# A change to a kernel

A Trainium2 kernel in raw Bass. Each change is traced through the code before it is run; then its result is given, and at the end why.

## The inputs

From the reference program:

~~~python
D_MODEL = 1024
BATCH = 1
SEQ = 512
DEPTH = 2
N_EVEN = (DEPTH + 1) // 2
N_ODD = DEPTH // 2
HEAD_DIM = 64
D_CONV_A = D_MODEL // 2
N_FOX_HEADS = (D_MODEL // 2) // HEAD_DIM
D_FOX = N_FOX_HEADS * HEAD_DIM
SHORT_CONV_WIDTH = 3
CONFORMER_CONV_WIDTH = 31
BLOCK_Q = 128
_FF_RAW = -(-8 * D_MODEL // 3)
D_FF = -(-_FF_RAW // 256) * 256
RMS_EPS = 1e-6
LN_EPS = 1e-5
OFF_GB = 0
OFF_GC = OFF_GB + D_CONV_A
OFF_XA = OFF_GC + D_CONV_A
OFF_Q = OFF_XA + D_CONV_A
OFF_K = OFF_Q + D_FOX
OFF_V = OFF_K + D_FOX
OFF_F = OFF_V + D_FOX
D_IN_EVEN = OFF_F + N_FOX_HEADS
N_A_LAYERS = DEPTH // 2
N_B_LAYERS = DEPTH - N_A_LAYERS
HG_EXPAND = 128
HG_HEADS = D_MODEL // HG_EXPAND
HG_DV = D_MODEL // HG_HEADS
HG_CHUNK = 32
ATT_HEAD_DIM = 64
ATT_Q_HEADS = D_MODEL // ATT_HEAD_DIM
ATT_KV_HEADS = 2
ATT_GROUP = ATT_Q_HEADS // ATT_KV_HEADS
WINDOW = 128
D_FF_2 = 2816
CONV_WIDTH = 3
EPS = 1e-6
F32 = jnp.float32
_drawn_inputs = setup_inputs
def setup_inputs(seed=0):
    out = dict(first_inputs(seed))
    for name, value in second_inputs(seed + 1).items():
        if name != "x":
            out[name + "_2"] = value
    return out
def setup_inputs(seed=0):
    import zlib
    import numpy as np
    out = dict(_drawn_inputs(seed))
    spreads = {}
    factors = {'b_pw1': 4.04,
     'ln_b': 4.315,
     'hg_norm_2': 6.962,
     'hg_lb_logits_2': 8.0,
     'hg_out_norm_2': 8.0,
     'kv_norm_2': 8.0,
     'attn_norm_2': 8.0,
     'attn_sinks_2': 8.0,
     'ffn_norm_2': 5.213,
     'ffn_conv_b_2': 8.0,
     'final_norm_2': 2.837}
    for name, (base, spread) in spreads.items():
        noise = np.random.default_rng([zlib.crc32(name.encode()), seed]).standard_normal(out[name].shape)
        drawn = base * np.exp(spread * noise) if base else spread * noise
        out[name] = __import__('jax').numpy.asarray(drawn.astype(out[name].dtype))
    for name, factor in factors.items():
        out[name] = (out[name] * factor).astype(out[name].dtype)
    return out
~~~

## The kernel

This version passes the check below. Parts that the changes do not touch are left out, as marked.

~~~python
from contextlib import ExitStack
import concourse.bass as bass
from concourse import mybir
F32 = mybir.dt.float32
F32R = mybir.dt.float32r
U32 = mybir.dt.uint32
ALU = mybir.AluOpType
ACT = mybir.ActivationFunctionType
AX_X = mybir.AxisListType.X
P = 128
T = 512
D = 1024
KC = D // P
TT = T // P
FF = 2816
FC = FF // P
FOX_HEADS, FOX_DIM = 8, 64
FOX_HALVES = (((0, (0, 3)), (1, (1, 2))), ((1, (1, 2)), (0, (3,))), ((0, (3,)), (1, (2,))), ((0, (3,)),))
HG_HEADS = 8
SWA_HEADS, SWA_DIM, WINDOW = 16, 64, 128
SHORT_TAPS, LONG_TAPS, FFN_TAPS = 3, 31, 3
RMS_EPS, LN_EPS = 1e-6, 1e-5
LOW_ROW = 32
NEVER = -1e30
LEVELS = (1, 2, 4, 8, 16, 32, 64)
FINE = 6
RING = 4
AHEAD = 3
HALF = FC // 2
PHASES = 4
SHIFTS = 16
CHANNELS = P // SHIFTS
GROUPS = P // CHANNELS
TAPS = SHIFTS - PHASES
STEPS = 3
COLS = T // PHASES
LEAD = 32
LAGS = SHIFTS // PHASES
REACH = COLS + (STEPS - 1) * TAPS // PHASES
LONG = REACH + LAGS - 1
# ... lines 41 to 48 stand in the diff
DVE_SLOTS = 2
HT = T // 2
PAIRS = KC // 2
SLOT_PARTS = (
    ("a_q", 4), ("a_k", 4), ("a_v", 4), ("a_conv", 12), ("a_out", 8), ("a_ffn_in", 2 * FC), ("a_ffn_out", FC),
    ("b_in", 16), ("b_out", 8), ("b_ffn_in", 2 * FC), ("b_ffn_out", FC),
    ("c_fq", 16), ("c_i", 8), ("c_g", 8), ("c_out", 8), ("c_ffn_in", 2 * FC), ("c_ffn_out", FC),
    ("d_kv", 2), ("d_q", 8), ("d_out", 8), ("d_ffn_in", 2 * FC), ("d_ffn_out", FC),
)
def starts(parts):
    at, out = 0, {}
    for name, n in parts:
        out[name] = at
        at += n
    return out, at
SLOT, N_SLOTS = starts(SLOT_PARTS)
VEC_PARTS = (
    ("mix_pre", 16), ("mix_post", 16), ("ffn_pre", 16), ("ffn_post", 16),
    ("w_forget", KC * FOX_HEADS), ("b_forget", 1), ("short_conv", SHORT_TAPS * 4),
    ("b_pw1", 16), ("w_dw", LONG_TAPS * KC), ("b_dw", KC), ("ln_g", KC), ("ln_b", KC), ("b_pw2", KC),
    ("hg_norm", KC), ("lb_logits", 2 * KC), ("hg_out_norm", 1), ("kv_norm", KC), ("attn_norm", KC),
    ("sinks", SWA_HEADS), ("ffn_norm_2", 2 * KC), ("ffn_conv_w", 2 * FFN_TAPS * FC), ("ffn_conv_b", 2 * FC),
    ("final_norm", KC),
)
VEC, N_VEC = starts(VEC_PARTS)
STATS = ("a_pre", "a_post", "a_fpre", "a_fpost", "b_pre", "b_post", "b_fpre", "b_fpost",
         "c_pre", "c_fpre", "d_pre", "d_fpre", "final")
DIRECT = ("c_head",)
# ... lines 77 to 101 left out
def conformer_order():
    items = []
    for c in range(KC):
        items.append(("slot", 2 * c))
        if c > CONV_LAG:
            items.append(("spread", c - CONV_LAG - 1))
        items += [("slot", 2 * c + 1), ("gated", c)]
        if c >= CONV_LAG:
            items.append(("conv", c - CONV_LAG))
    for c in range(KC - CONV_LAG, KC - 1):
        items += [("conv", c), ("spread", c - 1)]
    return items + [("spread", KC - 2), ("conv", KC - 1), ("spread", KC - 1)]
def build(nc, weights, vectors, squares, select_d, masks_d, x_t, out_t):
    with ExitStack() as ctx:
        def sb(name, shape, dt, where=ctx):
            return where.enter_context(nc.sbuf_tensor(name, shape, dt))
# ... lines 118 to 124 left out
        with ExitStack() as landing:
            raw = sb("raw", [P, RING, D], F32, landing)
        w_lo = sb("w_lo", [P, RING, D], F32R)
        w_hi = sb("w_hi", [P, RING, D], F32R)
        sq = sb("sq", [P, 2, T], F32)
        ut = sb("ut", [P, 2, T], F32)
        acc = sb("acc", [P, T], F32)
# ... lines 132 to 135 left out
        ones = sb("ones", [P, P], F32)
        small = sb("small", [P, 64], F32)
        shifted_gain = sb("shifted_gain", [P, KC], F32)
        rs_tok = sb("rs_tok", [P, TT], F32)
        eps = sb("eps", [P, 2], F32)
        with ExitStack() as fox:
            aq = sb("aq", [P, 4, 2, T], F32R, fox)
            ak_hi = sb("ak_hi", [P, 4, 2, T], F32R, fox)
            ak_lo = sb("ak_lo", [P, 4, 2, T], F32R, fox)
            av = sb("av", [P, TT, 512], F32, fox)
            az = sb("az", [P, T + SHORT_TAPS - 1], F32, fox)
            ap = sb("ap", [P, TT, T], F32, fox)
            with ExitStack() as early:
                wf_hi = sb("wf_hi", [P, KC, P // FOX_HEADS, FOX_HEADS], F32R, early)
                wf_lo = sb("wf_lo", [P, KC, P // FOX_HEADS, FOX_HEADS], F32R, early)
            apt = sb("apt", [P, TT, T], F32, fox)
            ac2 = sb("ac2", [P, T], F32R, fox)
            causal = sb("causal", [P, P], F32R, fox)
            ident_r = sb("ident_r", [P, P], F32R, fox)
            select = sb("select", [P, FOX_HEADS], F32R, fox)
            acat_hi = sb("acat_hi", [P, KC, T], F32R, fox)
            acat_lo = sb("acat_lo", [P, KC, T], F32R, fox)
        with ExitStack() as conf:
            by = sb("by", [P, KC, T], F32, conf)
            bshift = sb("bshift", [P, T], F32, conf)
            bsum = sb("bsum", [P, T], F32, conf)
            bmean = sb("bmean", [P, T], F32, conf)
            bvar = sb("bvar", [P, T], F32, conf)
            by_hi = sb("by_hi", [P, KC, T], F32R, conf)
            with ExitStack() as gated:
# ... lines 166 to 177 stand in the diff
                cq = sb("cq", [P, HG_HEADS, T], F32, qk)
                ck = sb("ck", [P, HG_HEADS, T], F32, qk)
            ccat_hi = sb("ccat_hi", [P, KC, T], F32R, hgrn)
            ccat_lo = sb("ccat_lo", [P, KC, T], F32R, hgrn)
            cf = sb("cf", [P, HG_HEADS, T], F32, hgrn)
            cv = sb("cv", [P, TT, D], F32, hgrn)
            cg = sb("cg", [P, KC, T], F32, hgrn)
            ca = sb("ca", [P, 4, T], F32, hgrn)
            ct1 = sb("ct1", [P, 4, T // 2], F32, hgrn)
            ct2 = sb("ct2", [P, 4, T // 4], F32, hgrn)
            rs_head = sb("rs_head", [P, T], F32, hgrn)
            cmask = sb("cmask", [P, len(LEVELS), T // 2], F32, hgrn)
        with ExitStack() as swa:
            dq = sb("dq", [P, 2, 2, T], F32R, swa)
            dk_hi = sb("dk_hi", [P, 2, T], F32R, swa)
            dk_lo = sb("dk_lo", [P, 2, 2, T], F32R, swa)
            dv = sb("dv", [P, TT, P], F32, swa)
            ds_ = sb("ds", [P, 2, TT, 2, 2 * WINDOW], F32, swa)
            dist = sb("dist", [P, 2 * WINDOW], F32, swa)
            dpt = sb("dpt", [P, TT, T], F32, swa)
            dcat_hi = sb("dcat_hi", [P, KC, T], F32R, swa)
            dcat_lo = sb("dcat_lo", [P, KC, T], F32R, swa)
        with ExitStack() as ffn:
            hid_hi = sb("hid_hi", [P, FC, T], F32R, ffn)
            hid_lo = sb("hid_lo", [P, FC, T], F32R, ffn)
            gconv = sb("gconv", [P, 2, T], F32, ffn)
        banks = ctx.enter_context(nc.psum_tensor("bank", [P, 8, T], F32))
        bank = [banks[:, i, :] for i in range(8)]
        STAT, TOK_STAT = bank[4], bank[5]
        agc, ay, ac = sq[:, 0, :], sq[:, 1, :], acc[0:FOX_HEADS, :]
        raw_landed = [sem(f"raw_landed{j}") for j in range(RING)]
        hi_ready, w_ready, slot_done = sem("hi_ready"), sem("w_ready"), sem("slot_done")
# ... lines 210 to 234 left out
        mask_step, y_kept, spread_full = sem("mask_step"), sem("y_kept"), sem("spread_full")
        bz_kept = sem("bz_kept")
        bz4_landed = [sem(f"bz4_landed{j}") for j in range(CONV_RING)]
        shift_full, shift_ready, b_sums, b_squares, mean_full, mean_ready, msq_ready, var_full, var_ready, xc_ready, yn_ready = (
            sem(n) for n in ("shift_full", "shift_ready", "b_sums", "b_squares", "mean_full", "mean_ready", "msq_ready",
                             "var_full", "var_ready", "xc_ready", "yn_ready"))
# ... lines 241 to 283 left out
        def ffn_full(eng, l, n):
# ... lines 285 to 287 left out
            else:
                eng.wait_ge(slot_done, SLOT[f"{l}_ffn_out"] + HALF * (half + 1))
            return bank[4 * (1 - half) + c]
        gated_dram = nc.dram_tensor("gated_dram", (CONV_RING, GROUPS, CHANNELS * PHASES, LONG), F32).ap()
        block = ctx.enter_context(nc.Block())
        @block.sync
        def _(sp):
# ... lines 295 to 308 left out
            sp.dma_start(ap[:, 0, 0:P], squares[:, P:2 * P]).then_inc(consts_landed, 16)
            sp.dma_start(select_raw, select_d).then_inc(consts_landed, 16)
            def loads(a, b):
                with sp.Fori(a // RING, b // RING) as i:
                    for j in range(RING):
                        sp.wait_ge(slot_done, RING * (i - 1) + j + 1)
                        sp.dma_start(raw[:, j, :], weights[bass.ds(RING * i + j, 1)].rearrange("o p n -> p (o n)"))\
                          .then_inc(raw_landed[j], 16)
            def load_next(s):
                sp.wait_ge(slot_done, s - RING + 1)
                load(s, s % RING, s)
            def load_taps():
                sp.wait_ge(taps_zeroed, 1)
                for i in range(SHIFTS):
                    a, r = i // PHASES, i % PHASES
                    k0, k1 = max(0, FIRST - i), min(WINDOW_TAPS, LONG_TAPS + FIRST - i)
                    tap = i + k0 - FIRST
                    of = vectors[:, VEC["w_dw"] + tap * KC:VEC["w_dw"] + (tap + k1 - k0) * KC].rearrange("(g c) n -> c g n", c=CHANNELS)
                    to = bwv[32 * a + r:32 * a + 32:PHASES, :, k0:k1, :].rearrange("c g k n -> c g (k n)")
                    sp.dma_start(to, of).then_inc(taps_landed, 16)
            def shift_gated(c):
                b = c % CONV_RING
                sp.wait_ge(bz_ready, c + 1)
                sp.dma_start(gated_dram[b].rearrange("g (c r) j -> (g c) r j", r=PHASES), bz[:, c % 2, :, :]).then_inc(bz_kept, 16)
                sp.wait_ge(bz_kept, 16 * (c + 1))
                if c >= CONV_RING:
                    sp.wait_ge(conv_full, TILES * (c - CONV_RING + 1))
                for a in range(LAGS):
# ... lines 337 to 346 stand in the diff
                shift_gated(c)
            last = first + RING + 2 * KC
            for s in range(last, last + -last % RING):
                load_next(s)
            loads(last + -last % RING, N_SLOTS - N_SLOTS % RING)
            for n in range(N_SLOTS - N_SLOTS % RING, N_SLOTS):
                load_next(n)
            for c in range(KC):
                if c in POOL_LAST:
                    sp.wait_ge(yp_ready, POOL_LAST.index(c) + 1)
                else:
                    sp.wait_ge(y_ready, DVE_LAST.index(c) + 1)
                sp.dma_start(out_t[:, c, :], m[:, c, :]).then_inc(y_stored, 16)
# ... lines 360 to 366 stand in the diff
                pool.wait_ge(scaled_out, c + 1)
                pool.tensor_tensor(m[:, c, :], m[:, c, :], rs[:, :], ALU.mult).then_inc(yp_ready, 1)
        @block.tensor
        def _(pe):
            def product(out, wh, wl, xh, xl, start, stop):
                pe.matmul(out, wh, xh, start=start, stop=False)
                pe.matmul(out, wh, xl, start=False, stop=False)
                return pe.matmul(out, wl, xh, start=False, stop=stop)
            def weight(part, j, k, n=P):
                return part[:, j, k * n:(k + 1) * n]
            def chunk(s, i, out, xh, xl, ready=None, ks=range(KC)):
                j = s % RING
                pe.wait_ge(w_ready, s + RING * i + 1)
                for k in ks:
                    if ready:
                        ready(k)
                    last = product(out, weight(w_hi, j, k), weight(w_lo, j, k), xh[:, k, :], xl[:, k, :],
                                   k == 0, k == KC - 1)
                if ks[-1] == KC - 1:
                    last.then_inc(slot_done, 1)
            def two_chunks(s, outs, xh, xl, ready, ready_hi=None):
                pe.wait_ge(w_ready, s + 2)
                for k in range(KC):
                    if k == 0 and ready_hi:
                        ready_hi()
                        for w in (w_hi, w_lo):
                            for e in range(2):
                                pe.matmul(outs[e][:, :], weight(w, (s + e) % RING, 0), xh[:, 0, :], start=w is w_hi, stop=False)
                        ready(0)
                        for e in range(2):
                            pe.matmul(outs[e][:, :], weight(w_hi, (s + e) % RING, 0), xl[:, 0, :], start=False, stop=False)
                        continue
                    ready(k)
                    for e in range(2):
                        j = (s + e) % RING
                        last = product(outs[e][:, :], weight(w_hi, j, k), weight(w_lo, j, k), xh[:, k, :], xl[:, k, :],
                                       k == 0, k == KC - 1)
                        if k == KC - 1:
                            last.then_inc(slot_done, 1)
            def token_major(s, banks, first, final, free=None):
                j = s % RING
                pe.wait_ge(w_ready, s + 1)
                for t in range(TT):
                    if free:
                        free(t)
                    for k in range(2):
                        xs = slice(t * P, (t + 1) * P)
                        kk = 2 * first + k
# ... lines 415 to 417 left out
                last.then_inc(slot_done, 1)
            def mean_square(name):
                if name == "final":
                    pe.wait_ge(acc_ready, ACC[name] + KC - 2)
                    pe.matmul(STAT[:, :], ones[:, :], acc[:, :], start=True, stop=False)
                    pe.wait_ge(sq_ready, SQ[name] + KC)
                    pe.matmul(STAT[:, :], ones[:, :], sq[:, (KC - 1) % 2, :], start=False, stop=True).then_inc(sum_full, 1)
                else:
                    pe.wait_ge(acc_ready, ACC[name] + KC - 1)
                    pe.matmul(STAT[:, :], ones[:, :], acc[:, :], start=True, stop=True).then_inc(sum_full, 1)
                if name in TOK:
                    for t in range(TT):
                        last = pe.matmul(TOK_STAT[:, t:t + 1], acc[:, t * P:(t + 1) * P], ones[:, 0:1], start=True, stop=True)
# ... lines 431 to 435 left out
            def half_chunk(s, half, out, xh, xl, ready=None, between=None):
                j = s % RING
# ... lines 438 to 446 left out
            def post_sums(stat, half):
                to = stat_bank(stat, half)[:, tokens(half)]
                pe.wait_ge(acc_ready, ACC[stat] + 3 + 4 * (half + 1))
                pe.matmul(to, ones[:, :], acc[:, tokens(half)], start=True, stop=True).then_inc(sum_full, 1)
            def halved_out(stat, part, xh, xl, ready, ready_hi=None):
# ... lines 452 to 459 left out
                for n in range(4):
                    half_chunk(s + 4 + n, 1, half_bank(stat, 1, n // 2)[:, tokens(n % 2)], xh, xl,
                               between=(lambda: post_sums(stat, 0)) if n == 1 else None).then_inc(slot_done, 1)
            def halved_in(stat, s):
                made, _, _, split = BOUNDARY[stat]
                for half in range(2):
                    for n in range(4):
# ... lines 467 to 471 left out
                        if half:
                            last.then_inc(slot_done, 1)
# ... lines 474 to 486 left out
            def feed_forward(l):
# ... lines 488 to 506 left out
                def back(half, n, i=0, first=False, final=False):
                    s = s1 + HALF * half + n
                    j = s % RING
                    pe.wait_ge(w_ready, s + RING * i + 1)
                    if half == 0:
                        pe.wait_ge(hid_ready, HID[l] + 2 * n + 2 * RING * i + 2)
                    for c in range(4):
                        for kk in range(2):
                            xs = [x[:, 2 * n + kk, :] if isinstance(i, int) else
                                  x[:, bass.ds(2 * RING * i + 2 * n + kk, 1), :].rearrange("p o t -> p (o t)")
                                  for x in (hid_hi, hid_lo)]
                            ws = [w[:, j, 512 * kk + P * c:512 * kk + P * (c + 1)] for w in (w_hi, w_lo)]
                            last = product(bank[4 * (1 - half) + c][:, :], *ws, *xs, first and kk == 0, final and kk == 1)
                        if final and c < 3:
                            last.then_inc(out_full, 1)
                    last.then_inc(slot_done, 1)
                def back_halved(n, halves, between=None):
                    s = s1 + HALF + n
                    j = s % RING
                    pe.wait_ge(w_ready, s + 1)
                    for c in range(4):
                        if between and c == 1:
                            between()
                        for kk in range(2):
                            ws = [w[:, j, 512 * kk + P * c:512 * kk + P * (c + 1)] for w in (w_hi, w_lo)]
                            for half in halves:
                                out = half_bank(f"{l}_fpost", half, c // 2)[:, tokens(c % 2)]
                                xh, xl = (x[:, 2 * n + kk, tokens(half)] for x in (hid_hi, hid_lo))
                                first, final = n == 0 and kk == 0 and c % 2 == 0, n == HALF - 1 and kk == 1
                                pe.matmul(out, ws[0], xh, start=first, stop=False, skip_group_check=True)
# ... lines 537 to 540 left out
                    if 1 in halves:
                        last.then_inc(slot_done, 1)
                for half in range(2):
# ... lines 544 to 553 left out
                    back(half, 0, first=True)
                    with pe.Fori(0, 2) as i:
                        for n in range(1, 1 + RING):
# ... lines 557 to 636 left out
            halved_in("a_fpost", SLOT["b_in"])
            def depthwise(c):
# ... lines 639 to 643 left out
                for i in range(GROUPS // TILES):
                    for q in range(STEPS):
                        at = q * TAPS // PHASES
                        for g in range(TILES):
                            last = pe.matmul(out[32 * g:32 * g + 32, i * COLS:(i + 1) * COLS], bw[:, b, TILES * i + g, q, :],
                                             bz4[:, b, TILES * i + g, at:at + COLS], start=(q == 0), stop=(q == STEPS - 1))
                            if q == STEPS - 1 and i == GROUPS // TILES - 1:
                                last.then_inc(conv_full, 1)
            def spread(c):
                pe.wait_ge(y_kept, c + 1)
                if c == 1:
                    pe.wait_ge(conv_made, 1)
                elif c > 1:
                    pe.wait_ge(xc_ready, c)
                for r in range(PHASES):
                    for i in range(GROUPS // TILES):
                        last = pe.matmul(bank[7][32 * i:32 * i + 32, r * COLS:(r + 1) * COLS], ident[:, PHASES - 1 - r::PHASES],
                                         ut[:, c % 2, i * COLS:(i + 1) * COLS], start=True, stop=True)
                        if r == PHASES - 1:
                            last.then_inc(spread_full, 1)
            for what, n in B_ITEMS:
                if what == "slot" and n >= 4:
                    pe.wait_ge(b_evac, n - 3)
                    chunk(SLOT["b_in"] + n, 0, bank[n % 4][:, :], u_hi, u_lo)
                    if n == 2 * CONV_LAG + 4:
                        pe.wait_ge(conv_made, 1)
                        pe.matmul(STAT[:, :], ones[:, :], by[:, 0, :], start=True, stop=True).then_inc(shift_full, 1)
                elif what == "conv":
                    depthwise(n)
                elif what == "spread":
                    spread(n)
            pe.wait_ge(shift_ready, 1)
            pe.wait_ge(b_sums, KC - 2)
            pe.matmul(STAT[:, :], ones[:, :], bsum[:, :], start=True, stop=False)
            pe.wait_ge(b_squares, KC - 2)
            pe.matmul(bank[7][:, :], ones[:, :], acc[:, :], start=True, stop=False)
            pe.wait_ge(xc_ready, KC)
            pe.matmul(STAT[:, :], ones[:, :], by[:, KC - 1, :], start=False, stop=True).then_inc(mean_full, 1)
            pe.wait_ge(sq_ready, SQ["b_var"] + KC)
            pe.matmul(bank[7][:, :], ones[:, :], sq[:, (KC - 1) % 2, :], start=False, stop=True).then_inc(var_full, 1)
            halved_out("b_post", "b_out", by_hi, by_lo, normed_input("b_ln"), high_input("b_ln"))
            feed_forward("b")
            halved_in("b_fpost", SLOT["c_fq"])
            for n in range(4, 16):
                pe.wait_ge(c_evac, n - 3)
                chunk(SLOT["c_fq"] + n, 0, bank[n % 4][:, :], u_hi, u_lo)
            def value_slot(n):
                def free(t):
                    if n == 0:
                        pe.wait_ge(c_evac, 2 * KC)
                    elif n == 4:
                        pe.wait_ge(i_evac, t + 1)
                token_major(SLOT["c_i"] + n, bank, n % 4, n % 4 == 3, free if n in (0, 4) else None)
            def gate_slot(n):
                if n < 2:
                    pe.wait_ge(co_evac, n + 1)
                else:
                    pe.wait_ge(g_evac, n - 1)
                chunk(SLOT["c_g"] + n, 0, bank[n % 2][:, :], u_hi, u_lo)
            def head_square(hd):
                pe.wait_ge(sq_ready, SQ["c_head"] + hd + 1)
                if hd < 4:
                    pe.wait_ge(co_evac, 4)
                    out = bank[2 + hd % 2]
                else:
                    pe.wait_ge(far_kept, 16)
                    out = bank[hd]
                if hd in (2, 3):
                    pe.wait_ge(rs_ln, RS["c_head"] + hd - 1)
                pe.matmul(out[:, :], ones[:, :], sq[:, hd % 2, :], start=True, stop=True).then_inc(sq_used, 1)
# ... lines 714 to 829 left out
            def window_values(c):
# ... lines 831 to 834 left out
                for n in range(TT):
                    pe.wait_ge(dpt_ready, 4 * c + n + 1)
                    first = 0 if n else 1
                    for kt in range(first, 2):
                        for e in range(2):
                            last = pe.matmul(o[64 * e:64 * e + 64, n * P:(n + 1) * P],
                                             dv[:, n - 1 + kt, 64 * kv:64 * kv + 64],
                                             dpt[:, n, (2 * kt + e) * P:(2 * kt + e + 1) * P],
                                             start=(kt == first), stop=(kt == 1))
# ... lines 844 to 878 left out
        def _(act):
            def log_table():
                act.preload_act_table_set("natural_log_exp_and_others")
            def high_part(s, i=0):
                j = s % RING
                act.wait_ge(raw_landed[j], 16 * i + 16 * (s // RING + 1))
                act.activation(w_hi[:, j, :], raw[:, j, :], ACT.Copy).then_inc(hi_ready, 1)
            def slot_over(s, i=0):
                act.wait_ge(slot_done, s + RING * i + 1)
                if s + AHEAD < N_SLOTS:
                    high_part(s + AHEAD, i)
            def square(name, c, src, bias=0.0):
# ... lines 891 to 895 left out
                act.activation(sq[:, c % 2, :], src, ACT.Square, bias=bias).then_inc(sq_ready, 1)
            def root(name, i=0, src=STAT, scale=1.0 / D, e=0, to=rs):
# ... lines 898 to 917 left out
            def first_slots(s, stat):
                for n in range(3):
                    slot_over(s + n)
# ... lines 921 to 924 left out
            def half_root(stat, half):
                n, t = RS[stat] + half, tokens(half)
                act.wait_ge(sum_full, SUM[stat] + half + 1)
                act.activation(rs[:, t], stat_bank(stat, half)[:, t], ACT.Ln, bias=eps[:, 0:1], scale=1.0 / D).then_inc(rs_ln, 1)
# ... lines 929 to 937 left out
            def keep_pair(stat, half, pair):
# ... lines 939 to 943 left out
                if stat == "b_post":
                    act.activation(sq[:, pair, 0:HT], src[:, 0:HT], ACT.Square, bias=col("b_pw2", n))
                    act.activation(sq[:, pair, HT:T], src[:, HT:T], ACT.Square, bias=col("b_pw2", n + 1)).then_inc(sq_ready, 1)
                else:
                    act.activation(sq[:, pair, :], src[:, :], ACT.Square).then_inc(sq_ready, 1)
# ... lines 949 to 956 left out
            def boundary(stat, last, s):
# ... lines 958 to 963 left out
                if "f" not in stat:
                    act.wait_ge(slot_done, s - 2)
# ... lines 966 to 974 left out
                act.wait_ge(slot_done, s)
# ... lines 976 to 982 left out
                slot_over(s + 1)
                root(split)
                slot_over(s + 2)
            def halved_out(stat, part):
                s = SLOT[part]
                for n in range(4):
                    act.wait_ge(slot_done, s + n + 1)
# ... lines 990 to 993 left out
            def feed_forward(l, second):
                s0, s1 = SLOT[f"{l}_ffn_in"], SLOT[f"{l}_ffn_out"]
                def pair(i, b, over=True):
                    j = 2 * i + b
                    if over:
                        slot_over(s0 + 2 * b, i)
# ... lines 1000 to 1008 left out
                    if over:
                        slot_over(s0 + 2 * b + 1, i)
# ... lines 1011 to 1013 left out
                slot_over(s0 + 3)
# ... lines 1015 to 1019 left out
            def way_back(l, half):
                s = SLOT[f"{l}_ffn_out"] + HALF * half
                with act.Fori(0, 2) as i:
                    for n in range(RING):
                        slot_over(s + n, i)
                for n in range(2 * RING, HALF - 1):
                    slot_over(s + n)
            def last_back(l, half):
                slot_over(SLOT[f"{l}_ffn_out"] + HALF * (half + 1) - 1)
            def halved_ffn_out(l):
# ... lines 1030 to 1034 left out
                for n in range(HALF - 4):
                    slot_over(s + HALF + n)
# ... lines 1037 to 1052 left out
            act.activation(ac2[:, :], ones[:, 0:1].to_broadcast([P, T]), ACT.Copy, scale=0.0).then_inc(zeroed, 1)
            first_slots(0, "a_pre")
            for n in range(8):
                if n >= 3:
                    slot_over(n)
# ... lines 1058 to 1071 left out
            slot_over(SLOT["a_v"])
# ... lines 1073 to 1075 left out
            for n in range(1, 4):
                slot_over(SLOT["a_v"] + n)
# ... lines 1078 to 1082 left out
            for hd in range(FOX_HEADS):
# ... lines 1084 to 1086 left out
                    after(act, pt_full, 4 * hd)
                    act.activation(ap[:, qb, 0:w], bank[4 + qb][:, 0:w], ACT.Exp, bias=nmax[:, i:i + 1],
                                   accum_out=rsum[:, i:i + 1]).then_inc(exp_ready, 1)
                def conv_over(n):
                    slot_over(SLOT["a_conv"] + n)
                    if n % 3 == 2:
                        high_of("a_gate", n // 3, acat_hi[:, n // 3, :])
                slots = range(hd * 12 // 8, (hd + 1) * 12 // 8)
                for n in slots[:-1]:
                    conv_over(n)
                for kt in range(TT):
                    act.wait_ge(pt_full, 4 * hd + kt + 1)
                    after(act, o_ready, 2 * hd)
                    act.activation(apt[:, kt, kt * P:T], bank[4 + kt][:, kt * P:T], ACT.Copy).then_inc(pt_ready, 1)
                conv_over(slots[-1])
                act.wait_ge(o_ready, 2 * hd + 2)
                to = acat_hi[rows_of(hd % 2), 4 + hd // 2, :].rearrange("p (b n) -> p b n", n=P)
                found = bank[3][:, :].rearrange("p (b n) -> p b n", n=P)
                for (_, dst), (r, src) in zip(halves_of(to), halves_of(found)):
                    act.activation(dst, src[r], ACT.Copy).then_inc(oh_ready, 1)
            log_table()
            halved_out("a_post", "a_out")
            feed_forward("a", None)
            halved_ffn_out("a")
            def square_made(c):
                act.wait_ge(xc_ready, c + 1)
                if c >= 2:
# ... lines 1114 to 1124 stand in the diff
                        square_made(KC - 2)
                    act.wait_ge(conv_full, TILES * (n + 1))
                    after(act, spread_full, TILES * (n - 1))
                    act.activation(ut[:, n % 2, :], bank[5 + n % 2][:, :], ACT.Copy).then_inc(y_kept, 1)
                elif what == "spread" and n == 0:
                    act.wait_ge(spread_full, TILES)
                    act.activation(by_phase(by[:, 0, :]), phase_bank(), ACT.Identity, bias=col("b_dw", 0)).then_inc(conv_made, 1)
                elif what == "spread" and n == 1:
                    act.wait_ge(shift_full, 1)
                    act.activation(bshift[:, :], STAT[:, :], ACT.Copy, scale=1.0 / P).then_inc(shift_ready, 1)
                elif what == "spread" and n < KC - 1:
                    square_made(n - 2)
            log_table()
            square_made(KC - 1)
            act.wait_ge(mean_full, 1)
            act.activation(bshift[:, :], STAT[:, :], ACT.Square, scale=1.0 / D).then_inc(msq_ready, 1)
            act.activation(bmean[:, :], STAT[:, :], ACT.Copy, scale=1.0 / D).then_inc(mean_ready, 1)
            act.wait_ge(var_ready, 1)
            root("b_var", src=bvar, scale=1.0, e=1)
            act.preload_act_table_set("silu_and_others")
            for c in range(KC):
                n, v = SPLIT["b_ln"] + c, VALUE["b_ln"] + c
                act.wait_ge(yn_ready, c + 1)
                act.wait_ge(u_ready, n - 1)
                for dst, done in ((by_hi[:, c, :], uh_ready), (ut[:, v % 2, :], ut_ready)):
                    act.activation(dst, by[:, c, :], ACT.Silu, bias=col("ln_b", c), scale=col("ln_g", c)).then_inc(done, 1)
            log_table()
# ... lines 1152 to 1159 left out
            for n in range(16):
                c = n // 2
                if 3 <= n < 15:
                    slot_over(SLOT["c_fq"] + n)
# ... lines 1164 to 1168 left out
            slot_over(SLOT["c_fq"] + 15)
            def value_over(n):
                if n % 4 < 3:
                    slot_over(SLOT["c_i"] + n)
                else:
                    half = slice(512 * (n // 4), 512 * (n // 4) + 512)
                    act.wait_ge(slot_done, SLOT["c_i"] + n + 1)
                    for t in range(TT):
                        act.activation(cv[:, t, half], bank[t][:, :], ACT.Copy, scale=rs_tok[:, t:t + 1]).then_inc(i_evac, 1)
                    slot_over(SLOT["c_i"] + n)
            def gate_over(n):
                slot_over(SLOT["c_g"] + n)
# ... lines 1181 to 1233 left out
            def add_over(l):
                for n in range(KC):
                    slot_over(SLOT[f"{l}_out"] + n)
# ... lines 1237 to 1246 left out
            slot_over(SLOT["d_kv"])
            act.wait_ge(slot_done, SLOT["d_kv"] + 2)
            scaled_input("d_q", "c_ffn")
            slot_over(SLOT["d_kv"] + 1)
# ... lines 1251 to 1272 left out
            slot_over(SLOT["d_q"])
            slot_over(SLOT["d_q"] + 1)
            window_exp(0)
            slot_over(SLOT["d_q"] + 2)
# ... lines 1277 to 1280 left out
            for c in range(KC):
# ... lines 1282 to 1290 left out
                if c + 3 < KC:
                    slot_over(SLOT["d_q"] + c + 3)
# ... lines 1293 to 1305 left out
        def _(dve):
            def low_part(s, i=0):
                j = s % RING
                dve.wait_ge(hi_ready, s + RING * i + 1)
# ... lines 1310 to 1324 left out
            def sum_squares(name, chunks=range(1, KC)):
                for c in chunks:
# ... lines 1327 to 1329 left out
                    dve.tensor_tensor(acc[:, :], sq[:, 0, :] if c == 1 else acc[:, :], sq[:, c % 2, :], ALU.add).then_inc(acc_ready, 1)
# ... lines 1331 to 1334 left out
            def add_pair(stat, half, pair):
                t = tokens(half)
                dve.wait_ge(sq_ready, SQ[stat] + 5 + 2 * half + pair)
                for i in range(2):
                    n = ACC[stat] + 3 + 4 * half + 2 * pair + i
                    dve.wait_ge(acc_ready, n if pair + i else ACC[stat] + 3)
                    dve.tensor_tensor(acc[:, t], acc[:, t], sq[:, pair, tokens(i)], ALU.add).then_inc(acc_ready, 1)
# ... lines 1342 to 1385 left out
            def add_out(l):
                for n in range(KC + 1):
                    if n < KC:
                        dve.wait_ge(slot_done, SLOT[f"{l}_out"] + n + 1)
# ... lines 1390 to 1410 left out
            def feed_forward(l, second):
# ... lines 1412 to 1414 left out
                def pair(i, b):
                    j = 2 * i + b
                    scaled = gconv if second is None else ut
                    dve.wait_ge(slot_done, s0 + 2 * j + 1)
# ... lines 1419 to 1435 left out
                    dve.wait_ge(slot_done, s0 + 2 * j + 2)
# ... lines 1437 to 1454 left out
            def way_back(l, half):
                s = SLOT[f"{l}_ffn_out"] + HALF * half
                with dve.Fori(0, 2) as i:
                    for n in range(RING):
                        low_over(s + n, i)
                for n in range(2 * RING, HALF - 1):
# ... lines 1461 to 1471 left out
            dve.memset(ones[:, :], 1.0).then_inc(consts_made, 1)
# ... lines 1473 to 1496 left out
            for n in range(8):
                dve.wait_ge(slot_done, n + 1)
# ... lines 1499 to 1507 left out
            for e in range(2):
                none = ones[rows_of(1 - e), 0:1].unsqueeze(2).to_broadcast([64, 4, T])
# ... lines 1510 to 1530 left out
            for hd in range(FOX_HEADS):
# ... lines 1532 to 1543 left out
                for n in range(hd * 12 // 8, (hd + 1) * 12 // 8):
                    c, kind = n // 3, n % 3
                    dve.wait_ge(slot_done, SLOT["a_conv"] + n + 1)
# ... lines 1547 to 1598 left out
            def sums(c):
                if c > 1:
                    dve.wait_ge(b_sums, c - 1)
                first = by[:, 0, :] if c == 1 else bsum[:, :]
                dve.tensor_tensor(bsum[:, :], first, by[:, c, :], ALU.add).then_inc(b_sums, 1)
            def squares_of(c):
                dve.wait_ge(sq_ready, SQ["b_var"] + c + 1)
                if c > 1:
                    dve.wait_ge(b_squares, c - 1)
                dve.tensor_tensor(acc[:, :], sq[:, 0, :] if c == 1 else acc[:, :], sq[:, c % 2, :], ALU.add).then_inc(b_squares, 1)
            def shifted(c):
                if c == 0:
                    dve.wait_ge(shift_ready, 1)
                    dve.tensor_tensor(by[:, 0, :], by[:, 0, :], bshift[:, :], ALU.subtract).then_inc(xc_ready, 1)
                    return
                dve.wait_ge(spread_full, TILES * (c + 1))
                dve.scalar_tensor_tensor(out=by_phase(by[:, c, :]), in0=phase_bank(), scalar=col("b_dw", c),
                                         in1=by_phase(bshift[:, :]), op0=ALU.add, op1=ALU.subtract).then_inc(xc_ready, 1)
            def tap_blocks(c):
                b = c % CONV_RING
                if c == 0:
                    dve.wait_ge(taps_landed, 16 * SHIFTS)
                    dve.wait_ge(mask_step, 4 + PHASES)
                if c >= CONV_RING:
                    dve.wait_ge(conv_full, TILES * (c - CONV_RING + 1))
                for q in range(STEPS):
                    full = [P, GROUPS, CHANNELS, PHASES]
                    ins = dve.tensor_tensor(bw[:, b, :, q, :].rearrange("p g (c r) -> p g c r", r=PHASES),
                                            bwv[:, :, TAPS * q:TAPS * q + PHASES, c].unsqueeze(2).to_broadcast(full),
                                            tap_mask[:, :, :].unsqueeze(1).to_broadcast(full), ALU.mult)
                ins.then_inc(bw_ready, 1)
            for what, n in B_ITEMS:
                if what == "slot":
                    dve.wait_ge(slot_done, SLOT["b_in"] + n + 1)
                    after(dve, bz_ready, n // 2 - 1)
# ... lines 1634 to 1641 stand in the diff
                    dve.wait_ge(b_evac, 2 * n + 1)
                    dve.wait_ge(b_sig, n + 1)
                    to = bz[:, n % 2, :, LEAD // PHASES:LEAD // PHASES + COLS].rearrange("p r j -> p j r")
                    value, gate = (ba[:, n % 2, i, :].rearrange("p (j r) -> p j r", r=PHASES) for i in range(2))
                    dve.scalar_tensor_tensor(out=to, in0=value, scalar=col("b_pw1", n), in1=gate, op0=ALU.add, op1=ALU.mult)\
                       .then_inc(bz_ready, 1)
# ... lines 1648 to 1665 stand in the diff
                                     op0=ALU.mult, op1=ALU.subtract).then_inc(var_ready, 1)
            dve.wait_ge(mean_ready, 1)
            def centred(c):
                dve.wait_ge(xc_ready, c + 1)
                dve.tensor_tensor(by[:, c, :], by[:, c, :], bmean[:, :], ALU.subtract).then_inc(xc_ready, 1)
            centred(0)
            centred(1)
            dve.wait_ge(rs_ready, RS["b_var"] + 1)
            for c in range(KC + 2):
                if c < KC:
                    dve.wait_ge(xc_ready, KC + c + 1)
                    dve.tensor_tensor(by[:, c, :], by[:, c, :], rs[:, :], ALU.mult).then_inc(yn_ready, 1)
                if c + 2 < KC:
                    centred(c + 2)
                if c >= 2:
                    low_of("b_ln", c - 2, by_lo[:, c - 2, :], by_hi[:, c - 2, :])
            halved_out("b_post", "b_out")
            feed_forward("b", None)
            halved_ffn_out("b")
            l0, l1, e0, e1 = col("lb_logits", 0, KC), col("lb_logits", KC, KC), small[:, 16:24], small[:, 24:32]
            lb, rest, top = small[:, 0:8], small[:, 8:16], small[:, 32:40]
            dve.tensor_tensor(top, l0, l1, ALU.max).then_inc(lb_step, 1)
            dve.wait_ge(lb_step, 1)
            dve.tensor_tensor(e0, l0, top, ALU.subtract).then_inc(lb_step, 1)
            dve.tensor_tensor(e1, l1, top, ALU.subtract).then_inc(lb_step, 1)
            dve.wait_ge(lb_step, 4)
            dve.tensor_tensor(top, e0, e1, ALU.add).then_inc(lb_step, 1)
            dve.wait_ge(lb_step, 5)
            dve.reciprocal(top, top).then_inc(lb_step, 1)
            dve.wait_ge(lb_step, 6)
# ... lines 1696 to 1700 left out
            for n in range(17):
                if n < 16:
                    c = n // 2
                    dve.wait_ge(slot_done, SLOT["c_fq"] + n + 1)
# ... lines 1705 to 1762 left out
            def gate_evac(n):
                dve.wait_ge(slot_done, SLOT["c_g"] + n + 1)
# ... lines 1765 to 1817 left out
            for e in range(2):
                none = ones[rows_of(1 - e), 0:1].unsqueeze(2).to_broadcast([64, 2, T])
# ... lines 1820 to 1828 left out
            def query_evac(n):
                dve.wait_ge(slot_done, SLOT["d_q"] + n + 1)
# ... lines 1831 to 1917 left out
    before = 0 if lv <= 1 else 2 + 6 * (lv - 2)
    return per_group * g + before + (pair + 1 if lv == 1 else 3 * pair + 2)
def kernel(**inputs):
# ... lines 1921 to 1924 left out
    def feature_slots(w):
        return w.reshape(KC, P, -1, P).transpose(2, 1, 0, 3).reshape(-1, P, D)
    def token_slots(w):
        return w.reshape(4, 2, P, -1, 512).transpose(3, 0, 2, 1, 4).reshape(-1, P, D)
    def woven(*parts):
        return np.stack(parts, 1).reshape(-1, P, D)
    def ffn(w_in, w_out):
        back = w_out.reshape(HALF, 2, P, 2, 512).transpose(3, 0, 2, 1, 4).reshape(-1, P, D)
# ... lines 1933 to 1936 left out
    hg = [w_hg[:, D * i:D * (i + 1)] for i in range(4)]
    slots = [feature_slots(part[3]), feature_slots(part[4]), token_slots(part[5]),
             woven(feature_slots(part[1]), feature_slots(part[2]), feature_slots(part[0])),
             feature_slots(a["w_out"][0]), *ffn(a["w_ffn_in"][0], a["w_ffn_out"][0]),
             woven(feature_slots(w_pw1[:, :D]), feature_slots(w_pw1[:, D:])), feature_slots(a["w_pw2"][0]),
# ... lines 1942 to 1947 left out
    assert weights.shape == (N_SLOTS, P, D)
# ... lines 1949 to 1983 left out
    return np.ascontiguousarray(out.transpose(1, 0, 2).reshape(D, T).T)[None]
~~~

## The check

Each version is built for the chip and then run in the instruction-level simulator with its race detector on. The run must end, and the outputs must be finite and agree with the reference within bounds. A version can fail by a data race, a semaphore race, a deadlock, NaN or inf, wrong values, a read of memory that it has not written, or a refusal by the build. The simulator fills memory that was never written with NaN and refuses most reads of bytes that still belong to an earlier tile.

## Change 1, to the kernel above

~~~diff
--- before.py
+++ after.py
@@ -41,8 +41,9 @@
 FIRST = LEAD - LONG_TAPS + 1 + PHASES - 1
 WINDOW_TAPS = (STEPS - 1) * TAPS + PHASES
 CONV_RING = 3
-CONV_LAG = 3
+CONV_LAG = 2
 TILES = P // 32
+TAPS_AT = 48
 LANDED = 16 * LAGS
 DVE_LAST, POOL_LAST = (0, 1, 3, 4, 6), (2, 5, 7)
 FIRST_TAPS = 3
@@ -166,12 +167,12 @@
                 bz = sb("bz", [P, 2, PHASES, LONG], F32, gated)
                 bz4 = sb("bz4", [P, CONV_RING, GROUPS, REACH], F32, gated)
                 bw = sb("bw", [P, CONV_RING, GROUPS, STEPS, 32], F32, gated)
-                bwv = sb("bwv", [P, GROUPS, WINDOW_TAPS, KC], F32, gated)
                 same = sb("same", [P, LAGS + 1, CHANNELS], F32, gated)
                 shift_of = sb("shift_of", [P, SHIFTS], F32, gated)
                 band = sb("band", [P, PHASES], F32, gated)
                 tap_mask = sb("tap_mask", [P, CHANNELS, PHASES], F32, gated)
                 ba = sb("ba", [P, 2, 2, T], F32, gated)
+                bwv = sb("bwv", [P, GROUPS, WINDOW_TAPS, KC], F32, gated)
             by_lo = sb("by_lo", [P, KC, T], F32R, conf)
         with ExitStack() as hgrn:
             with ExitStack() as qk:
@@ -337,10 +338,11 @@
                     of = gated_dram[b].rearrange("g m j -> m g j")[:, :, a:a + REACH]
                     sp.dma_start(bz4[32 * a:32 * a + 32, b, :, :], of).then_inc(bz4_landed[b], 16)
             first = SLOT["b_in"]
-            loads(RING, first - first % RING)
+            loads(RING, TAPS_AT)
+            load_taps()
+            loads(TAPS_AT, first - first % RING)
             for s in range(first - first % RING, first + RING):
                 load_next(s)
-            load_taps()
             for c in range(KC):
                 for s in (first + RING + 2 * c, first + RING + 2 * c + 1):
                     load_next(s)
@@ -360,7 +362,7 @@
             sp.wait_ge(y_stored, 16 * KC)
         @block.gpsimd
         def _(pool):
-            pool.wait_ge(slot_done, SLOT["b_in"])
+            pool.wait_ge(slot_done, SLOT["a_ffn_in"] + 4)
             pool.memset(bwv[:, :, :, :], 0.0).then_inc(taps_zeroed, 1)
             pool.wait_ge(rs_ready, RS["final"] + 1)
             for c in POOL_LAST:
@@ -1114,11 +1116,13 @@
                     act.wait_ge(b_squares, max(c - 2, 1))
                 act.activation(sq[:, c % 2, :], by[:, c, :], ACT.Square).then_inc(sq_ready, 1)
             for what, n in B_ITEMS:
-                if what == "slot" and n >= 3:
+                if what == "slot" and n % 2 == 0 and n >= 3:
                     slot_over(SLOT["b_in"] + n)
                 elif what == "gated":
                     act.wait_ge(b_evac, 2 * n + 2)
                     act.activation(ba[:, n % 2, 1, :], ba[:, n % 2, 1, :], ACT.Sigmoid, bias=col("b_pw1", KC + n)).then_inc(b_sig, 1)
+                    if n:
+                        slot_over(SLOT["b_in"] + 2 * n + 1)
                 elif what == "conv":
                     if n == KC - 1:
                         square_made(KC - 3)
@@ -1634,8 +1638,8 @@
                     dve.tensor_tensor(ba[:, n // 2 % 2, n % 2, :], bank[n % 4][:, :], rs[:, :], ALU.mult).then_inc(b_evac, 1)
                     if n % 2 == 0 and n:
                         low_over(SLOT["b_in"] + n)
-                    if n % 2 == 0 and n >= 4:
-                        tap_blocks(n // 2 - 2)
+                    if n % 2 == 0 and n:
+                        tap_blocks(n // 2 - 1)
                 elif what == "gated":
                     if n >= 2:
                         dve.wait_ge(bz_kept, 16 * (n - 1))
@@ -1648,18 +1652,18 @@
                     if n:
                         low_over(SLOT["b_in"] + 2 * n + 1)
                     if n == KC - 1:
-                        tap_blocks(KC - 2)
                         tap_blocks(KC - 1)
                 elif what == "spread" and n >= 1:
+                    if n >= 2:
+                        dve.wait_ge(xc_ready, n)
+                        sums(n - 1)
+                    if n >= 3:
+                        squares_of(n - 2)
+                    if n == KC - 1:
+                        squares_of(n - 1)
                     if n == 1:
                         shifted(0)
                     shifted(n)
-                    dve.wait_ge(xc_ready, n)
-                    if n >= 2:
-                        sums(n - 1)
-                    if n >= 3:
-                        squares_of(n - 2)
-            squares_of(KC - 2)
             dve.wait_ge(msq_ready, 1)
             dve.wait_ge(var_full, 1)
             dve.scalar_tensor_tensor(out=bvar[:, :], in0=bank[7][:, :], scalar=1.0 / D, in1=bshift[:, :],
~~~

### Trace

1. The diff, in order.
 - Constants: `CONV_LAG` 3 to 2 and a new `TAPS_AT = 48`. This touches `conformer_order`, the PE test `n == 2 * CONV_LAG + 4`, and the loads.
 - Allocation: `bwv` moves behind `ba` in `gated`, so `same`, `shift_of`, `band`, `tap_mask` and `ba` move down.
 - SP: `load_taps()` now sits between `loads(RING, 48)` and `loads(48, 96)`.
 - Pool: the `bwv` memset waits on `slot_done` >= `a_ffn_in`+4 instead of `b_in`.
 - ACT: odd `slot_over` calls move behind the sigmoid.
 - DVE slots: `tap_blocks(n // 2 - 1)` from n = 2, and the extra `tap_blocks(KC - 2)` is gone.
 - DVE spreads: `sums` and `squares_of` come before `shifted`, and `squares_of(6)` moves into spread 7.

2. Slot numbers: a_out 24, a_ffn_in 32, a_ffn_out 76, b_in 98. `loads(4, 48)` is Fori 1..11, `loads(48, 96)` is Fori 12..23, then `load_next` takes 96..101. Each slot is loaded once. The last wait before the taps is `slot_done` >= 44. The pool needs 36, so `taps_zeroed` arrives without any load beyond 47. No cycle here.

3. Is `bwv` free at count 36? Offsets are from the base shared by fox, conf and ffn. Conf holds `by` 16384, four maps 8192 and `by_hi` 16384: 40960. COLS is 128, REACH 134, LONG 137, WINDOW_TAPS 28. `bz` 4384 reaches 45344, `bz4` 25728 reaches 71072, `bw` 18432 reaches 89504. Then `same` 160, `shift_of` 64, `band` 16 and `tap_mask` 128, with padding, reach 89888, and `ba` 8192 reaches 98080. `bwv` is 14336: 98080 to 112416. Ffn is 45056 + 45056 + 4096 = 94208, so `bwv` lies 3872 bytes above `gconv`. The early zeroes and taps therefore survive layer a's feed forward.

4. Fox under `bwv`: `aq`, `ak_hi`, `ak_lo` 49152, `av` 57344, `az` 59400, then with padding `ap` 67616, `apt` 75808, `ac2` 77856, then `causal`, `ident_r`, `select` to 78912, `acat_hi` to 95296, `acat_lo` to 111680. Only `acat_lo` lies there, and its consumer is the a_out product. `slot_done` 36 is past all eight a_out slots (32). The Trainium skill's TensorE page says matmuls complete in program order, so those reads have ended. The early memset is ordered.

5. The moved small tensors: `same` through `tap_mask` now sit at 89504 to 89888, inside the last chunk of `hid_lo` (45056 to 90112). Formerly they began at 103840, above ffn. If they are made before layer a's way back ends, they collide. Their writer (`mask_step`) is in left-out lines, so the point cannot be closed. The printed lines show only that `tap_blocks(0)` waits for `mask_step` 8. `ba` also lies over `hid_lo` and `gconv`, but its first write waits on `slot_done` 99, after every layer a product and after `gconv` was used to make the hidden values.

6. Item order with lag 2. c = 0: slot0, slot1, gated0. c = 1: slot2, slot3, gated1. c = 2: slot4, slot5, gated2, conv0. c = 3: slot6, spread0, slot7, gated3, conv1. c = 7: slot14, spread4, slot15, gated7, conv5. Tail: conv6, spread5, spread6, conv7, spread7. Eight each of gated, conv and spread occur.

7. Shift mean: the PE test becomes n == 8. `conv_made` comes from ACT's spread0 at c = 3, before slot 8. ACT's spread1 (`shift_full`) and DVE's `shifted(0)` come at c = 4 behind slot 8. Closed by that order.

8. `tap_blocks`: slots 2, 4, ..., 14 give 0..6 and gated7 gives 7. Up to c = 5, conv c runs in trip c+2 and its taps are made in trip c+1. Ring reuse: `tap_blocks(3)` at slot 8 waits `conv_full` 4, and conv0 ran in trip 2. `tap_blocks(6)` waits 16 (conv3, trip 5). `tap_blocks(7)` waits 20 (conv4, trip 6). None waits for a later item. `tap_blocks(0)` waits `taps_landed` 256, which is 16 DMAs at 16 each; those DMAs were issued long before.

9. ACT slots: evens 4..14 come at the slot and odds 3..15 after gated 1..7, so 3..15 appear in ascending order, once each. Could DVE need a high part that ACT holds behind the sigmoid? DVE at slot 4 calls `low_over(4)`, which needs slot 7's high part from ACT's `slot_over(4)`, before gated2. The sigmoid needs `b_evac` 6, that is slot 5, whose weights were prepared by `slot_over(2)`. DVE's `low_over(5)` follows its own gated2, which needs `b_sig` 3, posted before `slot_over(5)`. The last trip repeats this: `slot_over(15)` wants slot 116, loaded by SP at c = 7 after `slot_done` 113. No cycle.

10. SP and the earlier conv: conv0 needs `bz4` for 0. SP reaches `shift_gated(0)` after loads 102 and 103, which wait for `slot_done` 99 and 100. `shift_gated(3)` waits `conv_full` 4, from trip 2. `shift_gated(7)` waits 20, from trip 6. PE slots 4 and 5 need only loads 102 and 103. ACT's conv0 wait precedes its slot 6, but PE's conv0 precedes slot 6 also.

11. DVE spreads. At spread 2, `xc_ready` is 2 and `sums(1)` reads complete `by` 0 and 1. At spread 3, `squares_of(1)` needs square 1, which ACT makes at its own spread 3 after `xc_ready` 2. It does not need `shifted(3)`, so moving it ahead makes no cycle. At spread 6, `squares_of(4)` needs `square_made(4)`, which needs `xc_ready` 5 and `b_squares` 2.

12. Tail: after `shifted(6)`, ACT's conv7 entry makes squares 5 and 6 (`xc_ready` 6 and 7, `b_squares` 3 and 4) before its `conv_full` 32 wait. DVE's spread 7 then does `sums(6)`, `squares_of(5)` and `squares_of(6)`, and `shifted(7)` waits `spread_full` 32. PE's spread 7 needs `y_kept` 8, which ACT posts without `b_squares` 6. `b_sums` and `b_squares` both end at 6 = KC - 2, as PE waits. `square_made(7)` waits `b_squares` 5, so `sq[1]` is free.

13. Banks and `ut`: conv c reuses the bank of conv c-2. PE's `spread(c-1)`, which precedes it up to c = 5, waited `y_kept` c. Conv6 follows spread4 (`y_kept` 5) and conv7 follows spread6 (`y_kept` 7), and they need 5 and 6. Bank 7 reuse is held by `xc_ready` c. ACT's `ut` rewrite waits `spread_full` 4(n-1). Closed.

14. Weighing: counts, ring reuse and cross-engine order all close. The riskiest new access is the early `bwv` fill during layer a's feed forward, closed by `SLOT["a_ffn_in"] + 4` and the 98080 offset. The open point is step 5, where mask construction over the last `hid_lo` chunk would give a race if placed early. No printed line places it there. The forecast is a pass.

Verdict before the run: it passes the check (chance of passing: 77 in 100).

### Result

The version failed with a data race.

~~~text
PsumBankConflict: PSUM bank conflict (core 0): DVE READ(bank) and the earlier PE WRITE(bank) both use PSUM bank 7, partitions 0-31, and nothing orders them: the earlier instruction is PE instruction #4102 and engine DVE is only synchronized with PE instructions through #4100.
Prior Instruction I-3973 :  PE Matmult wait:S[b_squares]>=6 out=[dt.float32@bank_set+3584:[[4096, 128], [1, 512]]] in=[dt.float32@acc_set:[[512, 128], [1, 512]], dt.float32@ones_set:[[128, 128], [1, 128]]] start_tensor_calc=True stop_tensor_calc=False tile_size=(128, 128) tile_position=(0, 0) 
Current Instruction I-13707 : DVE TensorScalarPtr wait:S[spread_full]>=32 out=[dt.float32@by_set+3584:[[4096, 128], [1, 4], [4, 128]]] in=[dt.float32@bank_set+3584:[[4096, 128], [1, 512]], dt.float32@vec_set+412:[[694, 128], [1, 1]], dt.float32@bshift_set:[[512, 128], [1, 4], [4, 128]]] op0=AluOpType.add reverse0=False op1=AluOpType.subtract reverse1=False apply_transpose=False is_tensor_scalar_addr=False is_scalar_tensor_tensor=True is_tensor_tensor_scan=False negate_second_output=False  update:S[xc_ready]++1
~~~

## Trying a fix

The message sets DVE's read of bank 7 after `spread_full` >= 32, which is `shifted(7)`, against PE's `acc` product into bank 7 after `b_squares` >= 6. PE issues that product after `spread(7)`, waiting only for `shift_ready`, `b_sums` and `b_squares`. Formerly `squares_of(KC - 2)` followed `shifted(7)`, so the sixth `b_squares` also meant that bank 7 had been read. The change puts `squares_of(n - 1)` ahead of `shifted(n)` at n = 7, so the count no longer says so, and PE may overwrite the last spread. The product needs `xc_ready` >= 8, which `shifted(7)` completes. PE already waits for that one line later; placing the product behind it keeps the change's DVE order. The neighbouring `bsum` product uses bank 4, whose reader `shift_ready` covers.

~~~diff
--- before.py
+++ after.py
@@ -679,7 +679,7 @@
             pe.matmul(STAT[:, :], ones[:, :], bsum[:, :], start=True, stop=False)
             pe.wait_ge(b_squares, KC - 2)
-            pe.matmul(bank[7][:, :], ones[:, :], acc[:, :], start=True, stop=False)
             pe.wait_ge(xc_ready, KC)
             pe.matmul(STAT[:, :], ones[:, :], by[:, KC - 1, :], start=False, stop=True).then_inc(mean_full, 1)
+            pe.matmul(bank[7][:, :], ones[:, :], acc[:, :], start=True, stop=False)
             pe.wait_ge(sq_ready, SQ["b_var"] + KC)
             pe.matmul(bank[7][:, :], ones[:, :], sq[:, (KC - 1) % 2, :], start=False, stop=True).then_inc(var_full, 1)
~~~

The eighth `xc_ready` comes from the very DVE instruction that reads bank 7, so both variance products now follow it. No count or allocation changes. `shifted(7)` needs only `spread_full` 32, posted by PE before this wait, so no cycle arises. `mean_full` now precedes the `acc` product, but its ACT readers use bank 4, and `var_full` still follows both variance products. A later fault hidden by this one, among left-out lines, is the remaining risk. Chance of passing: 90 in 100.

The patched version passed the check.

The run confirms that the new order satisfies the check; the patched version was not run on a chip. It cures the fault and keeps all of the change. The only overlap that it takes away, that of the `acc` product with `shifted(7)`, was the fault itself. "needs only `spread_full` 32" omits DVE's own order: `squares_of(6)` comes first and waits for ACT's square 6, still without a cycle. Putting `squares_of(6)` behind `shifted(7)` would also do.

## Why change 1 failed

The deciding rule, from the Trainium skill's PSUM page, is that two engines on one bank and quadrant must be ordered. A semaphore count does not order what stands behind its increment on the posting engine. Before the change DVE's program order put the last read of `phase_bank()` ahead of the last `b_squares` increment and also of the last `b_sums` increment, and PE waited for both. The change moved both `sums(6)` and `squares_of(6)` ahead of that read, so neither count protects the bank any more.

The kernel could also fail on a chip: that page describes `PSUM_COLLISION` with wrong reads, and the matmul may also overwrite spread data still needed.

The trace in hindsight. Step 13 went wrong: "Bank 7 reuse is held by `xc_ready` c ... Closed." That wait stands inside `spread(c)` and covers only one spread after another. The step never visited bank 7's next writer, the variance matmul after the item loop.

Step 12 had the facts in hand, with `squares_of(6)` before `shifted(7)`. It checked only that `b_squares` ends at 6 "as PE waits", and did not ask what else the sixth increment used to guarantee.

Step 14's "cross-engine order all close" falls with it. The mask placement left open in step 5 was no fault the check found: the patched version keeps that layout.

To carry over. When an incrementing instruction is moved ahead of another on the same engine, list every wait on that semaphore and check whether the accesses behind it relied on the instruction that has been overtaken, here the last read of a PSUM bank.
